# A change to a kernel

A Trainium2 kernel in raw Bass. Each change is traced through the code before it is run; then its result is given, and at the end why.

## The inputs

From the reference program:

~~~python
D_MODEL = 1024
BATCH = 1
SEQ = 128
DEPTH = 2
DEC_BATCH = 1
DEC_SEQ = 128
PAST_LEN = 128
GRID_W = 64
N_HEADS = 4
QK_NOPE = 128
QK_ROPE = 64
V_DIM = 128
Q_LORA = 384
KV_LORA = 256
POOL_W = 512
POOL_GROUPS = 4
POOL_WINDOWS = (2, 4, 8, 16)
POOL_CH = POOL_W // POOL_GROUPS
D_MIX = N_HEADS * V_DIM + POOL_W
D_IN = Q_LORA + KV_LORA + QK_ROPE + POOL_W
D_FF = 2816
N_EXPERTS = 8
TOP_K = 2
D_FF_EXPERT = 3584
N_DENSE = (DEPTH + 1) // 2
N_MOE = DEPTH // 2
ROPE_BASE = 10000.0
EPS = 1e-6
Q_BLOCK = 128
kernel_name = "hymba_mla_pool_prefix_dit_step"
_drawn_inputs = setup_inputs
def setup_inputs(seed: int = 0) -> dict:
    key = jax.random.key(seed)
    ks = iter(jax.random.split(key, 32))
    f32 = jnp.float32
    def nrm(shape, fan_in, mult=1.0):
        return jax.random.normal(next(ks), shape, f32) * (mult * fan_in ** -0.5)
    def gain(shape):
        return 1.0 + 0.02 * jax.random.normal(next(ks), shape, f32)
    return {
        "x_prompt": jax.random.normal(next(ks), (BATCH, SEQ, D_MODEL), f32),
        "x_sample": jax.random.normal(next(ks), (DEC_BATCH, DEC_SEQ, D_MODEL), f32),
        "c": jax.random.normal(next(ks), (DEC_BATCH, D_MODEL), f32),
        "cache_ckv": jax.random.normal(next(ks), (DEC_BATCH, DEPTH, PAST_LEN, KV_LORA), f32),
        "cache_kpe": jax.random.normal(next(ks), (DEC_BATCH, DEPTH, PAST_LEN, QK_ROPE), f32),
        "c_ctx": jax.random.normal(next(ks), (D_MODEL,), f32),
        "norm1_g": gain((DEPTH, D_MODEL)),
        "norm2_g": gain((DEPTH, D_MODEL)),
        "w_ada": nrm((DEPTH, D_MODEL, 6 * D_MODEL), D_MODEL, 0.5),
        "b_ada": 0.02 * jax.random.normal(next(ks), (DEPTH, 6 * D_MODEL), f32),
        "w_in": nrm((DEPTH, D_MODEL, D_IN), D_MODEL),
        "q_norm_g": gain((DEPTH, Q_LORA)),
        "kv_norm_g": gain((DEPTH, KV_LORA)),
        "w_uq": nrm((DEPTH, Q_LORA, N_HEADS * (QK_NOPE + QK_ROPE)), Q_LORA),
        "w_ukv": nrm((DEPTH, KV_LORA, N_HEADS * (QK_NOPE + V_DIM)), KV_LORA),
        "w_pool": nrm((DEPTH, POOL_GROUPS, POOL_CH, POOL_CH), POOL_CH),
        "pool_scale": gain((DEPTH, POOL_W)),
        "w_out": nrm((DEPTH, D_MIX, D_MODEL), D_MIX),
        "ffn_w_gate": nrm((N_DENSE, D_MODEL, D_FF), D_MODEL),
        "ffn_w_up": nrm((N_DENSE, D_MODEL, D_FF), D_MODEL),
        "ffn_w_down": nrm((N_DENSE, D_FF, D_MODEL), D_FF),
        "moe_w_router": nrm((N_MOE, D_MODEL, N_EXPERTS), D_MODEL),
        "moe_w_gate": nrm((N_MOE, N_EXPERTS, D_MODEL, D_FF_EXPERT), D_MODEL),
        "moe_w_up": nrm((N_MOE, N_EXPERTS, D_MODEL, D_FF_EXPERT), D_MODEL),
        "moe_w_down": nrm((N_MOE, N_EXPERTS, D_FF_EXPERT, D_MODEL), D_FF_EXPERT),
        "final_norm_g": gain((D_MODEL,)),
    }
def setup_inputs(seed=0):
    import zlib
    import numpy as np
    out = dict(_drawn_inputs(seed))
    spreads = {}
    factors = {'cache_kpe': 3.466,
     'norm1_g': 2.874,
     'norm2_g': 3.145,
     'q_norm_g': 7.433,
     'kv_norm_g': 2.89,
     'pool_scale': 5.742,
     'final_norm_g': 2.796}
    for name, (base, spread) in spreads.items():
        noise = np.random.default_rng([zlib.crc32(name.encode()), seed]).standard_normal(out[name].shape)
        drawn = base * np.exp(spread * noise) if base else spread * noise
        out[name] = __import__('jax').numpy.asarray(drawn.astype(out[name].dtype))
    for name, factor in factors.items():
        out[name] = (out[name] * factor).astype(out[name].dtype)
    return out
~~~

## The kernel

This version passes the check below. Parts that the changes do not touch are left out, as marked.

~~~python
import numpy as np
import concourse.bass as bass
from concourse import mybir
from contextlib import ExitStack
D = 1024
T = 128
DEPTH = 2
PAST = 128
GRID_W = 64
NH = 4
NOPE = 128
ROPE = 64
# ... lines 13 to 16 left out
NG = len(POOL_WINDOWS)
POOL_W = 512
FF = 2816
# ... lines 20 to 23 left out
KD = D // 128
# ... lines 25 to 27 left out
ADA = 6 * D
ADA_COLS = 512
ADA_ITEMS = ADA // ADA_COLS
FC = 256
FSTEPS = FF // FC
# ... lines 33 to 37 left out
PIECES = 7
# ... lines 39 to 44 left out
C_ID, C_ROT, C_COS, C_SIN, C_TRI, C_IOTA, C_CNT = (128 * i for i in range(7))
C_SEL = C_CNT + NG * 128
C_COLS = C_SEL + 2
V_BADA, V_N1, V_N2 = 0, 96, 112
V_FIN, V_PS, V_QG, V_KG, V_CC, V_C = (128 + i for i in (0, 8, 16, 22, 26, 34))
V_B_ROWS = 42
def constants():
# ... lines 52 to 70 left out
    for g, w in enumerate(POOL_WINDOWS):
        cnt = np.minimum(t + w // 2, T) - np.maximum(t - w // 2, 0)
        out[:, C_CNT + g * 128:C_CNT + (g + 1) * 128] = (1.0 / cnt).astype(np.float32)
    out[0:4, C_SEL:C_SEL + 2] = np.tile(np.eye(2), (2, 1))
# ... lines 75 to 95 stand in the diff
N0 = len(STREAM)
MOE0 = -(-N0 // SLOTS) * SLOTS
PIECE0 = [2 * sum(x[0] not in DIRECT for x in STREAM[:n]) for n in range(N0 + 1)]
MP0 = PIECE0[N0]
def first(kind, l, j):
# ... lines 101 to 106 stand in the diff
for _n, _x in enumerate(STREAM):
    _count[_n % SLOTS] += 16 * TRANSFERS.get(_x[0], 1)
    ARRIVED.append(_count[_n % SLOTS])
MOE_ARRIVED = list(_count)
PER_EXPERT = [len(range(s, E_ITEMS, SLOTS)) for s in range(SLOTS)]
DIRECT_USED = {("cache", 0): 1, ("uq", 0): 2, ("uq", 1): 2, ("ukv", 0): 3, ("pool", 0): 4}
# ... lines 113 to 120 left out
        for what, at in (("g", piece_g(c)), ("u", piece_u(c)), ("d", piece_d(c))):
            if 0 <= 2 * i - at < 4:
                return what, c, (2 * i - at) // 2
def program(nc, ins, consts, y_prompt, y_sample, new_ckv, new_kpe):
# ... lines 125 to 133 left out
    with ctx:
        place_at = [-(-nc.sbuf_base // 32) * 32]
        def sb(name, *shape, dt=f32):
            t = nc.alloc_sbuf_tensor_at(name, list(shape), dt, offset=place_at[0])
            place_at[0] += -(-4 * int(np.prod(shape[1:])) // 32) * 32
            return t
        def sem(name):
            return ctx.enter_context(nc.semaphore(name))
        ring = sb("ring", 128, SLOTS, SLOT)
        high = sb("high", 128, PIECES, PIECE, dt=f32r)
        low = sb("low", 128, PIECES, PIECE, dt=f32r)
        cst = sb("cst", 128, C_COLS)
        xT = sb("xT", 128, KD, N2)
        sq = sb("sq", 128, KD, N2)
        ones = sb("ones", 128, 128)
        vecT = sb("vecT", 128, 128 + V_B_ROWS)
        silu_f = sb("silu_f", 128, KD, 2)
# ... lines 151 to 157 stand in the diff
        stat = sb("stat", 128, 64)
        rt8 = sb("rt8", 128, 2, 8)
        rti = sb("rti", 128, 2, 8, dt=u32)
        oh = sb("oh", 128, 4, 2, NE)
        over = sb("over", 128, 1, dt=i32)
# ... lines 163 to 166 left out
        def view(t, at, *shape):
            a = t[:, at:at + words(*shape)]
            if len(shape) == 1:
                return a
            names = "abcd"[:len(shape)]
            return a.rearrange(f"p ({' '.join(names)}) -> p {' '.join(names)}", **dict(zip(names, shape)))
# ... lines 173 to 184 stand in the diff
        cqT = cut(KQ, N2)
        ckvT = cut(KK, T + T + PAST)
# ... lines 187 to 192 left out
        qq = arena[:, at[0] - (NH + 2) * N2:at[0]]
# ... lines 194 to 216 left out
        ps = ctx.enter_context(nc.psum_tensor("ps", [128, 8, 512], f32))
        in_slot = [sem(f"in_slot{i}") for i in range(SLOTS)]
        high_ready, low_ready, pieces_used, direct_used = (sem(x) for x in ("high_ready", "low_ready", "pieces_used", "direct_used"))
# ... lines 220 to 224 left out
        mrow_ready, modT_done, mod_ready, amod_ready = (sem(x) for x in ("mrow_ready", "modT_done", "mod_ready", "amod_ready"))
# ... lines 226 to 231 left out
        k_ready, v_ready, s_done, nmx_ready, p_ready, pn_ready = (sem(x) for x in ("k_ready", "v_ready", "s_done", "nmx_ready", "p_ready", "pn_ready"))
        pT_done, pT_low_ready, pT_high_ready, o_done, oh_ready, ol_ready = (sem(x) for x in ("pT_done", "pT_low_ready", "pT_high_ready", "o_done", "oh_ready", "ol_ready"))
# ... lines 234 to 245 left out
        ident = cst[:, C_ID:C_ID + 128]
# ... lines 247 to 259 left out
        def raw_piece(n, half):
            kind, _, j = STREAM[n]
# ... lines 262 to 268 left out
        def halves(q, like):
            for t in (high, low):
                a = t[:, q % PIECES, :]
                if len(like.shape) == 4:
                    yield a.rearrange("p (k o n) -> p k o n", k=KD, o=2)
                else:
                    yield a.rearrange("p (k n) -> p k n", k=like.shape[1])
        def free(eng, n):
            kind, l, j = STREAM[n]
            if kind in DIRECT:
# ... lines 279 to 288 stand in the diff
            def by_rows(name):
                return ins[name].rearrange("l (k p) n -> l p k n", p=128)
            w = {x: by_rows(y) for x, y in (("ada", "w_ada"), ("in", "w_in"), ("uq", "w_uq"), ("ukv", "w_ukv"), ("out", "w_out"),
                                            ("gate", "ffn_w_gate"), ("up", "ffn_w_up"), ("down", "ffn_w_down"))}
# ... lines 293 to 298 left out
            sp.dma_start(cst[:, :], consts).then_inc(small_in, 16)
# ... lines 300 to 302 left out
            for n, (kind, l, j) in enumerate(STREAM):
# ... lines 304 to 312 left out
                elif kind == "uq":
                    a, b = ((0, 2), (2, KQ))[j]
                    sp.dma_start(slot(n, b - a, NH * (NOPE + ROPE)), w["uq"][l][:, a:b, :]).then_inc(s, 16)
                elif kind == "ukv":
                    sp.dma_start(slot(n, KK, NH * (NOPE + VD)), w["ukv"][l]).then_inc(s, 16)
                elif kind == "ada":
                    b, half = divmod(j, 2)
                    sp.dma_start(slot(n, KD // 2, ADA_COLS), w["ada"][l][:, half * (KD // 2):(half + 1) * (KD // 2), b * ADA_COLS:(b + 1) * ADA_COLS]).then_inc(s, 16)
                elif kind == "down":
                    k = FC // 128
                    sp.dma_start(slot(n, k, D), w["down"][l // 2][:, j * k:(j + 1) * k, :]).then_inc(s, 16)
                else:
                    a, b = IN_COLS[j] if kind == "in" else (j * 256, (j + 1) * 256)
                    sp.dma_start(slot(n, KD, b - a), w[kind][l if kind in ("in", "out") else l // 2][:, :, a:b]).then_inc(s, 16)
# ... lines 327 to 369 left out
            sp.wait_ge(stored, 16 * (2 + 2 * DEPTH))
        @block.gpsimd
        def _(pool):
# ... lines 373 to 399 left out
        def _(act):
# ... lines 401 to 406 left out
            def upto(q_end):
                for q in range(split[0], min(q_end, MP0)):
                    n = next(n for n in range(N0) if PIECE0[n + 1] > q)
                    half = q - PIECE0[n]
                    if half == 0:
                        act.wait_ge(in_slot[n % SLOTS], ARRIVED[n])
                    if q >= PIECES:
                        act.wait_ge(pieces_used, q - PIECES + 1)
                    raw = raw_piece(n, half)
                    A(next(halves(q, raw)), raw, ACT.Copy).then_inc(high_ready, 1)
                    split[0] = q + 1
            AHEAD = PIECES - 1
            act.wait_ge(vecT_ready, 1)
            A(silu_f[:, :, :].rearrange("p k c -> p c k"), vecT[:, V_CC:V_CC + 2 * KD].rearrange("p (c k) -> p c k", c=2), ACT.Silu).then_inc(silu_ready, 1)
            act.wait_ge(silu_ready, 1)
            A(silu_c[:, :, 0:2], silu_f[:, :, :], ACT.Copy).then_inc(siluh_ready, 1)
# ... lines 423 to 426 left out
                A(rs[:, :], rs[:, :], ACT.Sqrt).then_inc(rt_ready, 1)
            def norm_b(t):
# ... lines 429 to 448 stand in the diff
                A(cqT[:, 0:2, :], ps[:, 1, :], ACT.Copy)
                A(cqT[:, 2, :], ps[:, 2, 0:N2], ACT.Copy)
                A(kpe_raw, ps[:, 2, N2:2 * N2], ACT.Copy)
                step(A(rqk, ps[:, 3, :], ACT.Copy))
                A(sqqk[:, 0:KQ, :], cqT, ACT.Square)
                A(sqqk[:, KQ:, :], rqk, ACT.Square).then_inc(sqqk_ready, 1)
# ... lines 455 to 461 stand in the diff
                A(qpe, ps[:, 3, :], ACT.Copy).then_inc(qraw_ready, 1)
                act.wait_ge(direct_used, 4 * l + DIRECT_USED["ukv", 0])
# ... lines 464 to 475 stand in the diff
                act.wait_ge(direct_used, 4 * l + DIRECT_USED["pool", 0])
                for g in range(NG):
                    last = A(hx[:, NH + g, 0, :], ps[:, 6 + g // 2, (g % 2) * N2:(g % 2 + 1) * N2], ACT.Copy, scale=vecT[:, V_PS + NG * l + g:V_PS + NG * l + g + 1])
                last.then_inc(pooledh_ready, 1)
# ... lines 480 to 485 stand in the diff
                act.wait_ge(kv_out_ready, l + 1)
                act.dma_start(new_ckv[0, l], kv_out[:, l, 0:KL]).then_inc(stored, 16)
# ... lines 488 to 493 stand in the diff
            for c in range(FSTEPS):
                upto(end("gate", 0, c) + AHEAD)
                act.wait_ge(pieces_used, end("gate", 0, c))
                if c >= 2:
                    act.wait_ge(fh_ready, c - 1)
                A(fsg[:, c % 2, :], ps[:, 0, :], ACT.Silu).then_inc(fsg_ready, 1)
                upto(end("up", 0, c) + AHEAD)
                act.wait_ge(fh_ready, c + 1)
# ... lines 502 to 511 stand in the diff
            A(h2[:, 0, 512:1024], ps[:, 1, :], ACT.Copy)
            A(h2[:, 1, 0:512], ps[:, 2, :], ACT.Copy)
            A(h2[:, 1, 512:1024], ps[:, 3, :], ACT.Copy).then_inc(h2_ready, 1)
# ... lines 515 to 517 left out
            A(stat[:, 28:29], stat[:, 0:1], ACT.Copy).then_inc(esg_ready, 1)
            def take_xg(n):
                act.wait_ge(gat_done, n)
                for q in range(2):
                    last = A(xg[:, 0, 4 * q:4 * q + 4, :], ps[:, 6 + q, :].rearrange("p (k t) -> p k t", k=4), ACT.Copy)
                last.then_inc(xgh_ready, 1)
            def take_Y():
                A(Y[:, 0:512], ps[:, 4, :], ACT.Copy)
                A(Y[:, 512:1024], ps[:, 5, :], ACT.Copy).then_inc(Y_ready, 1)
            def experts(rnd):
                take_xg(9 * rnd + 1)
                with act.Fori(0, NE) as e:
                    k = e + NE * rnd
                    done = [0]
                    def upto_e(z):
                        for i in range(done[0], min(z, E_PIECES)):
# ... lines 534 to 537 left out
                            act.wait_ge(pieces_used, k * E_PIECES + (MP0 + i - PIECES + 1))
                            A(high[:, (MP0 + i) % PIECES, :], ring[:, s, half * PIECE:(half + 1) * PIECE], ACT.Copy).then_inc(high_ready, 1)
                            done[0] = i + 1
                    upto_e(AHEAD)
                    act.wait_ge(pieces_used, k * E_PIECES + MP0)
                    take_Y()
                    for c in range(ESTEPS + 1):
                        upto_e((piece_g(c) if c < ESTEPS else piece_d(c - 2)) + 4 + AHEAD)
                        if c:
                            act.wait_ge(ehT_done, k * ESTEPS + c)
                            A(hTm[:, 0, :, :], ps[:, 2, :].rearrange("p (r t) -> p r t", t=128), ACT.Copy).then_inc(ehTh_ready, 1)
                        if c < ESTEPS:
                            act.wait_ge(pieces_used, k * E_PIECES + (MP0 + piece_g(c) + 4))
# ... lines 551 to 554 left out
                act.wait_ge(pieces_used, NE * (rnd + 1) * E_PIECES + MP0)
# ... lines 556 to 563 left out
            for b in range(4):
                A(yout[:, b * 512:(b + 1) * 512], ps[:, 1 + b, :], ACT.Copy).then_inc(y_ready, 1)
        @block.vector
        def _(dve):
# ... lines 568 to 570 left out
            AHEAD = PIECES - 1
            def upto(q_end):
                for q in range(split[0], min(q_end, MP0)):
                    n = next(n for n in range(N0) if PIECE0[n + 1] > q)
                    raw = raw_piece(n, q - PIECE0[n])
                    hi, lo = halves(q, raw)
                    dve.wait_ge(high_ready, q + 1)
                    V.tensor_tensor(lo, raw, hi, ALU.subtract).then_inc(low_ready, 1)
                    split[0] = q + 1
            dve.wait_ge(vecT_done, 1)
            V.tensor_copy(vecT[:, :], ps[:, 0, 0:128 + V_B_ROWS]).then_inc(vecT_ready, 1)
# ... lines 582 to 587 left out
            V.tensor_tensor(silu_c[:, :, 2:4], silu_f[:, :, :], silu_c[:, :, 0:2], ALU.subtract).then_inc(silul_ready, 1)
            dve.wait_ge(vecT_ready, 1)
            def norm_a(t):
                dve.wait_ge(ss_done, t + 1)
                V.tensor_scalar(rs[:, :], ps[:, 0, 0:N2], 1.0 / D, EPS, ALU.mult, ALU.add).then_inc(ms_ready, 1)
# ... lines 593 to 598 left out
                else:
                    step(V.tensor_tensor(hT[:, :, :], xT[:, :, :], rs[:, :].rearrange("p (o t) -> p o t", o=1).to_broadcast([128, KD, N2]), ALU.mult))
            def norm_b(t, halves_too=True):
                l, i = divmod(t, 2)
                for q in range(2):
                    for k in range(4 * q, 4 * q + 4):
                        for b in range(2):
                            x = hT[:, k, b * T:(b + 1) * T]
                            last = V.tensor_scalar(x, x, amod[:, l, i, k, b:b + 1], mod[:, l, 24 * i + k, b:b + 1], ALU.mult, ALU.add)
                    last.then_inc(h_ready, 1)
                if halves_too:
                    for q in range(2):
# ... lines 611 to 634 stand in the diff
                    last = V.scalar_tensor_tensor(x, src(k, b), mod[:, l, 24 * i + 16 + k, b:b + 1], x, ALU.mult, ALU.add)
                if k == KD - 1:
                    last.then_inc(x_ready, 1)
                    dve.wait_ge(x_ready, 2 * l + i + 2)
            def mixer(l):
                dve.wait_ge(direct_used, 4 * l + DIRECT_USED["cache", 0])
                if l:
                    dve.wait_ge(pieces_used, end("down", 0, FSTEPS - 1))
# ... lines 643 to 651 stand in the diff
                if l:
                    dve.wait_ge(pool_ready, l)
# ... lines 654 to 657 left out
                V.tensor_scalar(sqqk[:, 2, :], ps[:, 1, 0:N2], 1.0 / QL, EPS, ALU.mult, ALU.add)
                V.tensor_scalar(sqqk[:, 3, :], ps[:, 1, N2:2 * N2], 1.0 / KL, EPS, ALU.mult, ALU.add).then_inc(msqk_ready, 1)
                dve.wait_ge(kpe_rot_done, l + 1)
                V.tensor_copy(kpeT[:, 0:T], kpe_raw[:, 0:T])
                V.tensor_tensor(kpeT[:, T:2 * T], kpe_raw[:, T:2 * T], cst[:, C_COS:C_COS + T], ALU.mult)
                step(V.tensor_tensor(rope_t[:, 0, :], ps[:, 2, 0:T], cst[:, C_SIN:C_SIN + T], ALU.mult))
                V.tensor_tensor(kpeT[:, T:2 * T], kpeT[:, T:2 * T], rope_t[:, 0, :], ALU.add).then_inc(kpe_ready, 1)
                dve.wait_ge(rtqk_ready, l + 1)
                step(V.reciprocal(sqqk[:, 0:2, :], sqqk[:, 0:2, :]))
                for m in range(KQ):
                    V.scalar_tensor_tensor(cqT[:, m, :], cqT[:, m, :], vecT[:, V_QG + KQ * l + m:V_QG + KQ * l + m + 1], sqqk[:, 0, :], ALU.mult, ALU.mult)
# ... lines 669 to 675 stand in the diff
                V.tensor_tensor(q2[:, :, T:], q2[:, :, T:], cos, ALU.mult)
                step(V.tensor_tensor(rope_t, ps[:, 2, 0:N2].rearrange("p (j t) -> p j t", j=2), sin, ALU.mult))
                V.tensor_tensor(q2[:, :, T:], q2[:, :, T:], rope_t, ALU.add).then_inc(qpe_ready, 1)
                dve.wait_ge(direct_used, 4 * l + DIRECT_USED["ukv", 0])
# ... lines 680 to 685 stand in the diff
                step(V.reduce_max(mx[:, :, 1], ps[:, 4:8, T:3 * T], AX.X))
                V.tensor_scalar(stat[:, 8:16], stat[:, 0:8], -SCALE, None, ALU.mult).then_inc(nmx_ready, 1)
                dve.wait_ge(p_ready, l + 1)
                step(V.reciprocal(stat[:, 16:24], stat[:, 16:24]))
# ... lines 690 to 695 stand in the diff
                dve.wait_ge(pooledh_ready, l + 1)
                for g in range(NG):
                    last = V.scalar_tensor_tensor(hx[:, NH + g, 1, :], ps[:, 6 + g // 2, (g % 2) * N2:(g % 2 + 1) * N2],
                                                  vecT[:, V_PS + NG * l + g:V_PS + NG * l + g + 1], hx[:, NH + g, 0, :], ALU.mult, ALU.subtract)
                last.then_inc(pooledl_ready, 1)
                dve.wait_ge(oh_ready, l + 1)
                for i in range(2):
                    last = V.tensor_tensor(hx[:, 2 * i:2 * i + 2, 1, :], ps[:, 4 + i, :].rearrange("p (h t) -> p h t", h=2), hx[:, 2 * i:2 * i + 2, 0, :], ALU.subtract)
# ... lines 704 to 715 stand in the diff
                dve.wait_ge(pieces_used, end("up", 0, c))
                dve.wait_ge(fsg_ready, c + 1)
                V.tensor_tensor(fh[:, c % 2, :], fsg[:, c % 2, :], ps[:, 1, :], ALU.mult).then_inc(fh_ready, 1)
                dve.wait_ge(fxh_ready, c + 1)
                dve.wait_ge(fh_ready, c + 1)
# ... lines 721 to 736 stand in the diff
            step(V.tensor_copy(lg, ps[:, 4, 0:16].rearrange("p (b e) -> p b e", b=2)))
# ... lines 738 to 751 left out
            V.tensor_tensor(oh[:, 2, :, :], oh[:, 0, :, :], oh[:, 1, :, :], ALU.add).then_inc(sel_ready, 1)
# ... lines 753 to 775 left out
            def place(rnd):
                if rnd:
                    V.tensor_scalar(oh[:, 0, :, :], oh[:, 0, :, :], -128.0, None, ALU.add).then_inc(shift_ready, 1)
# ... lines 779 to 798 left out
            def add_up(done):
                for r, bank in enumerate(COMBINE_BANKS):
                    dve.wait_ge(cmb_done, done + (r + 1))
                    a = acc[:, 2 * r:2 * r + 2, :]
                    V.tensor_tensor(a, a, ps[:, bank, :].rearrange("p (k t) -> p k t", k=2), ALU.add).then_inc(acc_ready, 1)
            def experts(rnd):
                place(rnd)
                take_xg(9 * rnd + 1)
                with dve.Fori(0, NE) as e:
# ... lines 808 to 819 left out
                    for c in range(ESTEPS):
# ... lines 821 to 824 left out
                        dve.wait_ge(pieces_used, k * E_PIECES + (MP0 + piece_u(c) + 4))
                        dve.wait_ge(esg_ready, k * ESTEPS + (c + 2))
                        V.tensor_tensor(hm[:, c % 2, :], sg[:, c % 2, :], ps[:, 1, :], ALU.mult).then_inc(eh_ready, 1)
# ... lines 828 to 843 left out
        def _(pe):
            mm = nc.tensor.matmul
# ... lines 846 to 849 left out
            def piece(q, k):
                pe.wait_ge(low_ready, q + 1)
                return tuple(t[:, q % PIECES, :].rearrange("p (k n) -> p k n", k=k) for t in (high, low))
# ... lines 853 to 857 left out
            for b in range(2):
                for k in range(KD):
                    last = nc.tensor.transpose(ps[:, 1 + 2 * b + k // 4, (k % 4) * 128:(k % 4 + 1) * 128], xin[:, b, k * 128:(k + 1) * 128], ident)
            last.then_inc(xT_done, 1)
            pe.wait_ge(ones_set, 1)
            def norm(t):
# ... lines 864 to 866 left out
                for k in range(KD):
                    last = mm(ps[:, 0, 0:N2], ones[:, :], sq[:, k, :], start=k == 0, stop=k == KD - 1)
# ... lines 869 to 898 stand in the diff
                    if waits and k % 4 == 0:
                        pe.wait_ge(hx_ready, waits + k // 4)
                    xh, xl = hx[:, k, 0, :], hx[:, k, 1, :]
                    mm(out, hi[:, k, :], xh, start=k == 0, stop=False)
                    mm(out, hi[:, k, :], xl, start=False, stop=False)
                    last = mm(out, lo[:, k, :], xh, start=False, stop=k == KD - 1)
                last.then_inc(pieces_used, 1)
            def half_bank(bank, half):
                return ps[:, bank, half * N2:(half + 1) * N2]
            def direct(out, ws, x):
                for k, w in enumerate(ws):
                    last = mm(out, w, x[:, k, :], start=k == 0, stop=k == len(ws) - 1)
                return last
            def mixer(l):
                cache = slot(arrived("cache", l, 0), 3, 128)
# ... lines 914 to 917 left out
                for m in range(3):
                    last = nc.tensor.transpose(ps[:, 3, m * 128:(m + 1) * 128], cache[:, m, :], ident)
# ... lines 920 to 929 stand in the diff
                for m in range(KK):
                    last = mm(ps[:, 1, N2:2 * N2], ones[:, :], sqqk[:, KQ + m, :], start=m == 0, stop=m == KK - 1)
# ... lines 932 to 937 stand in the diff
                w1 = slot(arrived("uq", l, 1), 1, NH * (NOPE + ROPE))
                wq = [w0[:, 0, :], w0[:, 1, :], w1[:, 0, :]]
                for h in range(NH):
                    a = h * (NOPE + ROPE)
                    direct(half_bank(4 + h // 2, h % 2), [w[:, a:a + NOPE] for w in wq], cqT)
# ... lines 943 to 945 left out
                last.then_inc(direct_used, 1)
# ... lines 947 to 957 stand in the diff
                last.then_inc(direct_used, 1)
# ... lines 959 to 961 left out
                for h in range(NH):
                    pp = slice(64 * (h % 2), 64 * (h % 2) + 64)
                    for b, (a, z) in enumerate(((0, T), (T, 3 * T))):
# ... lines 965 to 980 stand in the diff
                    o = half_bank(4 + h // 2, h % 2)
                    vh = slice(h * VD, (h + 1) * VD)
                    mm(o[:, 0:T], v[:, 0, vh], pT[:, h, 0:128], start=True, stop=True)
                    mm(o[:, T:], v[:, 1, vh], pT[:, h, 128:256], start=True, stop=False)
                    last = mm(o[:, T:], v[:, 2, vh], pT[:, h, 256:384], start=False, stop=True)
                last.then_inc(o_done, 1)
# ... lines 987 to 998 stand in the diff
                pe.wait_ge(fx_ready, c + 1)
                for k in range(FC // 128):
                    hi, lo = piece(first("down", 0, c) + k, 1)
                    xh, xl = fx[:, c % 2, k, 0, :], fx[:, c % 2, k, 1, :]
                    for m in range(KD):
                        o = half_bank(2 + m // 2, m % 2)
                        a, z = c == 0 and k == 0 and m % 2 == 0, c == FSTEPS - 1 and k == FC // 128 - 1
                        mc = slice(m * 128, (m + 1) * 128)
                        mm(o, hi[:, 0, mc], xh, start=a, stop=False, skip_group_check=True)
                        mm(o, hi[:, 0, mc], xl, start=False, stop=False, skip_group_check=True)
                        last = mm(o, lo[:, 0, mc], xh, start=False, stop=z, skip_group_check=True)
                    last.then_inc(pieces_used, 1)
            for c in range(FSTEPS):
                for w, kind in enumerate(("gate", "up")):
                    if c:
# ... lines 1014 to 1027 stand in the diff
            for b in range(2):
                for k in range(KD):
                    last = nc.tensor.transpose(ps[:, 2 * b + k // 4, (k % 4) * 128:(k % 4 + 1) * 128], hT[:, k, b * T:(b + 1) * T], ident)
            last.then_inc(h2T_done, 1)
            pe.wait_ge(kv_out_ready, 2)
            for b in range(2):
                for k in range(KD):
                    last = mm(ps[:, 4, b * NE:(b + 1) * NE], hT[:, k, b * T:(b + 1) * T], wr[:, k, :], start=k == 0, stop=k == KD - 1)
# ... lines 1036 to 1057 left out
            def experts(rnd):
# ... lines 1059 to 1067 left out
                with pe.Fori(0, NE) as e:
# ... lines 1069 to 1072 left out
                    def into_hidden(bank, i):
                        for q in range(4):
                            hi, lo = piece_e(i + q, 2)
# ... lines 1076 to 1081 left out
                            last.then_inc(pieces_used, 1)
# ... lines 1083 to 1088 left out
                    def down(c):
                        pe.wait_ge(ehT_ready, k * ESTEPS + (c + 2))
                        for r in range(EC // 128):
                            hi, lo = piece_e(piece_d(c) + r, 1)
# ... lines 1093 to 1099 left out
                            last.then_inc(pieces_used, 1)
# ... lines 1101 to 1128 left out
            pe.wait_ge(h_ready, 2 * 2 * DEPTH + 1)
# ... lines 1130 to 1154 left out
~~~

## The check

Each version is built for the chip and then run in the instruction-level simulator with its race detector on. The run must end, and the outputs must be finite and agree with the reference within bounds. A version can fail by a data race, a semaphore race, a deadlock, NaN or inf, wrong values, a read of memory that it has not written, or a refusal by the build. The simulator fills memory that was never written with NaN and refuses most reads of bytes that still belong to an earlier tile. The race detector takes semaphore waits and drains, with what follows from them, as order. Queue order serves between TensorE's matmuls and transposes, except in the row-tile case below; on another engine it does not order a compute instruction's write after an earlier compute instruction's read, whatever the distance. It also counts as data races, when nothing orders them, two engines on one PSUM bank and 32-partition quadrant, reads included; two matmuls from different row tiles of one tiling mode into one bank and quadrant; and two Pool instructions in which different Q7 cores both read or both write the same 16 partitions, the cores being counted from each operand's start partition. A wait on an engine's compute instruction covers its earlier compute instructions. Most reads of SBUF or PSUM bytes last written under another tensor's name are refused, padding included.

## Change 1, to the kernel above

~~~diff
--- before.py
+++ after.py
@@ -75,21 +75,41 @@
     return out
 DIRECT = ("cache", "uq", "ukv", "pool")
 IN_COLS = ((0, 256), (256, 512), (512, QL + KL + ROPE), (704, 960), (960, 1216))
-ADA_AFTER = {c: c for c in range(FSTEPS)}
+ADA_PLACES = {
+    ("start", 0): ((0, 1, 2, 3), (6, 7), 5),
+    ("latents", 0): ((4, 5, 6), (6, 7), 0),
+    ("softmax", 0): ((7,), (0, 1), 2),
+    ("out", 0): ((8, 9), (6, 7), 5),
+    ("norm2", 0): ((10, 11), (6, 7), 5),
+    ("ffn", 1): ((12,), (6, 6), 7),
+    ("ffn", 3): ((13,), (6, 6), 7),
+    ("ffn", 5): ((14,), (6, 6), 7),
+    ("ffn", 7): ((15,), (6, 6), 7),
+    ("norm1", 1): ((16,), (6, 6), 7),
+    ("latents", 1): ((17, 18), (6, 7), 0),
+    ("softmax", 1): ((19,), (0, 1), 2),
+    ("out", 1): ((20, 21), (6, 7), 5),
+    ("norm2", 1): ((22, 23), (6, 7), 5),
+}
+ADA_PLACE = {m: place for place, (blocks, _, _) in ADA_PLACES.items() for m in blocks}
+assert sorted(ADA_PLACE) == list(range(DEPTH * ADA_ITEMS))
+def blocks_at(*place):
+    return ADA_PLACES[place][0] if place in ADA_PLACES else ()
 def stream():
-    def ada(l, j):
-        return [("ada", l, 2 * j), ("ada", l, 2 * j + 1)]
-    out = [x for j in range(ADA_ITEMS) for x in ada(0, j)]
+    def ada(*place):
+        return [("ada",) + divmod(2 * m + i, 2 * ADA_ITEMS) for m in blocks_at(*place) for i in range(2)]
+    out = ada("start", 0)
     for l in range(DEPTH):
-        out += [("cache", l, 0)] + [("in", l, j) for j in range(5)]
-        out += [("uq", l, 0), ("uq", l, 1), ("ukv", l, 0), ("pool", l, 0)] + [("out", l, j) for j in range(4)]
+        out += [("cache", l, 0)] + ada("norm1", l) + [("in", l, j) for j in range(5)] + ada("latents", l)
+        out += [("uq", l, 0), ("uq", l, 1), ("ukv", l, 0)] + ada("softmax", l) + [("pool", l, 0)]
+        out += [("out", l, 0), ("out", l, 1)] + ada("out", l) + [("out", l, 2), ("out", l, 3)] + ada("norm2", l)
         if l == 0:
             for c in range(FSTEPS):
                 out += [("gate", l, c), ("up", l, c)]
                 if c:
                     out += [("down", l, c - 1)]
-                out += ada(1, c)
-            out += [("down", l, FSTEPS - 1)] + ada(1, FSTEPS)
+                out += ada("ffn", c)
+            out += [("down", l, FSTEPS - 1)]
     return out
 STREAM = stream()
 ITEM = {x: n for n, x in enumerate(STREAM)}
@@ -101,6 +121,10 @@
     return PIECE0[ITEM[kind, l, j]]
 def end(kind, l, j):
     return PIECE0[ITEM[kind, l, j] + 1]
+def ada_first(m):
+    return first("ada", *divmod(2 * m, 2 * ADA_ITEMS))
+def ada_end(m):
+    return ada_first(m) + 4
 TRANSFERS = {"cache": 3}
 _count = [0] * SLOTS
 ARRIVED = []
@@ -151,7 +175,7 @@
         silu_c = sb("silu_c", 128, KD, 4, dt=f32r)
         mod = sb("mod", 128, DEPTH, 48, 2)
         amod = sb("amod", 128, DEPTH, 2, KD, 2)
-        mrow = sb("mrow", 4, ADA_COLS)
+        mrow = sb("mrow", 4, 2, ADA_COLS)
         rs = sb("rs", 128, N2)
         wr = sb("wr", 128, KD, NE)
         kv_out = sb("kv_out", 128, DEPTH, KL + ROPE)
@@ -173,12 +197,12 @@
         hx = sb("hx", 128, KD, 2, N2, dt=f32r)
         hid = sb("hid", 128, 2 * NH * 3 * 128)
         arena_at = place_at[0]
-        arena = sb("arena", 128, 9344)
+        arena = sb("arena", 128, 9216)
         assert place_at[0] <= nc.sbuf_usable_end, (place_at[0], nc.sbuf_usable_end)
         at = [0]
         def cut(*shape):
             at[0] += words(*shape)
-            assert at[0] <= 9344, at[0]
+            assert at[0] <= 9216, at[0]
             return view(arena, at[0] - words(*shape), *shape)
         xin = view(arena, 0, 2, D)
         vrow = view(arena, 2 * D, 2, 128)
@@ -279,10 +303,10 @@
                 eng.wait_ge(direct_used, 4 * l + DIRECT_USED[kind, j])
             else:
                 eng.wait_ge(low_ready, PIECE0[n + 1])
-        def rows_bank(l, j):
-            return 6 + j % 2 if l == 0 else 6
-        def turned_bank(l):
-            return 5 if l == 0 else 7
+        def mod_rows_of(m):
+            return ps[0:4, ADA_PLACES[ADA_PLACE[m]][1][m % 2], :]
+        def mod_turned(m):
+            return ps[:, ADA_PLACES[ADA_PLACE[m]][2], 0:8]
         block = ctx.enter_context(nc.Block())
         @block.sync
         def _(sp):
@@ -429,20 +453,22 @@
                 for q in range(2):
                     act.wait_ge(h_ready, 2 * t + q + 1)
                     A(hx[:, 4 * q:4 * q + 4, 0, :], hT[:, 4 * q:4 * q + 4, :], ACT.Copy).then_inc(hxh_ready, 1)
-            def take_rows(l, j):
-                m = l * ADA_ITEMS + j
-                act.wait_ge(pieces_used, end("ada", l, 2 * j + 1))
-                if m:
-                    act.wait_ge(modT_done, m)
-                A(mrow[:, :], ps[0:4, rows_bank(l, j), :], ACT.Copy).then_inc(mrow_ready, 1)
+            def take_rows(m):
+                act.wait_ge(pieces_used, ada_end(m))
+                if m >= 2:
+                    act.wait_ge(modT_done, m - 1)
+                A(mrow[:, m % 2, :], mod_rows_of(m), ACT.Copy).then_inc(mrow_ready, 1)
             norm_a(0)
-            for j in range(ADA_ITEMS):
-                upto(end("ada", 0, 2 * j + 1) + AHEAD)
-                take_rows(0, j)
+            for m in blocks_at("start", 0):
+                upto(ada_end(m) + AHEAD)
+                take_rows(m)
             def mixer(l):
                 if l:
-                    upto(first("in", l, 0) + AHEAD)
+                    upto(PIECE0[ITEM["cache", l, 0]] + AHEAD)
                     norm_a(2 * l)
+                    for m in blocks_at("norm1", l):
+                        upto(ada_end(m))
+                        take_rows(m)
                 norm_b(2 * l)
                 upto(end("in", l, 2) + AHEAD)
                 act.wait_ge(pieces_used, end("in", l, 2))
@@ -455,7 +481,9 @@
                 upto(end("in", l, 4) + AHEAD)
                 act.wait_ge(msqk_ready, l + 1)
                 A(sqqk[:, 0:2, :], sqqk[:, 2:4, :], ACT.Sqrt).then_inc(rtqk_ready, 1)
-                upto(end("in", l, 4) + PIECES)
+                for m in blocks_at("latents", l):
+                    upto(ada_end(m))
+                    take_rows(m)
                 act.wait_ge(direct_used, 4 * l + DIRECT_USED["uq", 0])
                 A(qT[:, 0:2, :], ps[:, 4, :], ACT.Copy)
                 A(qT[:, 2:4, :], ps[:, 5, :], ACT.Copy)
@@ -464,12 +492,15 @@
                 for h, b in enumerate((4, 5, 3, 1)):
                     last = A(kT[:, h, :], ps[:, b, 0:3 * 128], ACT.Copy)
                 last.then_inc(k_ready, 1)
+                upto(PIECE0[ITEM["ukv", l, 0]] + PIECES)
                 act.wait_ge(nmx_ready, l + 1)
                 for h in range(NH):
                     for b, (a, z) in enumerate(((0, T), (T, 3 * T))):
                         last = A(p[:, h, a:z], ps[:, 4 + h, a:z], ACT.Exp, bias=stat[:, 8 + 2 * h + b:9 + 2 * h + b],
                                  scale=SCALE, accum_out=stat[:, 16 + 2 * h + b:17 + 2 * h + b])
                 last.then_inc(p_ready, 1)
+                for m in blocks_at("softmax", l):
+                    take_rows(m)
                 act.wait_ge(pT_done, l + 1)
                 A(pT[:, 0, :], ps[:, 1, 0:3 * 128], ACT.Copy)
                 A(pT[:, 1, :], ps[:, 2, 0:3 * 128], ACT.Copy).then_inc(pT_low_ready, 1)
@@ -480,6 +511,9 @@
                 act.wait_ge(o_done, l + 1)
                 A(hx[:, 0:2, 0, :], ps[:, 4, :].rearrange("p (h t) -> p h t", h=2), ACT.Copy)
                 A(hx[:, 2:4, 0, :], ps[:, 5, :].rearrange("p (h t) -> p h t", h=2), ACT.Copy).then_inc(oh_ready, 1)
+                for m in blocks_at("out", l):
+                    upto(ada_end(m) + AHEAD)
+                    take_rows(m)
                 upto(end("out", l, 3) + AHEAD)
                 act.wait_ge(kv_outT_done, l + 1)
                 A(kv_out[:, l, :], ps[:, 4, 0:KL + ROPE], ACT.Copy).then_inc(kv_out_ready, 1)
@@ -488,6 +522,9 @@
                 act.dma_start(new_kpe[0, l], kv_out[:, l, KL:KL + ROPE]).then_inc(stored, 16)
                 upto(end("out", l, 3) + PIECES)
                 norm_a(2 * l + 1)
+                for m in blocks_at("norm2", l):
+                    upto(ada_end(m))
+                    take_rows(m)
                 if l == 0:
                     norm_b(1)
             mixer(0)
@@ -502,10 +539,9 @@
                 if c >= 2:
                     act.wait_ge(pieces_used, end("down", 0, c - 2))
                 A(fx[:, c % 2, :, 0, :], fh[:, c % 2, :].rearrange("p (k t) -> p k t", t=N2), ACT.Copy).then_inc(fxh_ready, 1)
-                upto(end("ada", 1, 2 * c + 1) + AHEAD)
-                take_rows(1, c)
-            upto(end("ada", 1, 2 * FSTEPS + 1) + AHEAD)
-            take_rows(1, FSTEPS)
+                for m in blocks_at("ffn", c):
+                    upto(ada_end(m) + AHEAD)
+                    take_rows(m)
             mixer(1)
             act.wait_ge(h2T_done, 1)
             A(h2[:, 0, 0:512], ps[:, 0, :], ACT.Copy)
@@ -611,24 +647,24 @@
                         dve.wait_ge(hxh_ready, 2 * t + q + 1)
                         x = slice(4 * q, 4 * q + 4)
                         V.tensor_tensor(hx[:, x, 1, :], hT[:, x, :], hx[:, x, 0, :], ALU.subtract).then_inc(hx_ready, 1)
-            def take_mod(l, j):
-                dve.wait_ge(modT_done, l * ADA_ITEMS + j + 1)
+            def take_mod(m):
+                l, j = divmod(m, ADA_ITEMS)
+                dve.wait_ge(modT_done, m + 1)
                 bias = vecT[:, V_BADA + 48 * l + 4 * j:V_BADA + 48 * l + 4 * j + 4].rearrange("p (m o) -> p m o", o=1).to_broadcast([128, 4, 2])
-                V.tensor_tensor(mod[:, l, 4 * j:4 * j + 4, :], ps[:, turned_bank(l), 0:8].rearrange("p (m c) -> p m c", c=2), bias, ALU.add).then_inc(mod_ready, 1)
-            def take_amod(l):
-                dve.wait_ge(mod_ready, (l + 1) * ADA_ITEMS)
-                for i, (sc, vg) in enumerate(((8, V_N1), (32, V_N2))):
-                    g = vecT[:, vg + KD * l:vg + KD * (l + 1)].rearrange("p (m o) -> p m o", o=1).to_broadcast([128, KD, 2])
-                    last = V.scalar_tensor_tensor(amod[:, l, i, :, :], mod[:, l, sc:sc + KD, :], 1.0, g, ALU.add, ALU.mult)
-                last.then_inc(amod_ready, 1)
-                dve.wait_ge(amod_ready, l + 1)
+                V.tensor_tensor(mod[:, l, 4 * j:4 * j + 4, :], mod_turned(m).rearrange("p (m c) -> p m c", c=2), bias, ALU.add).then_inc(mod_ready, 1)
+            def take_amod(l, i):
+                dve.wait_ge(mod_ready, l * ADA_ITEMS + 6 * i + 4)
+                sc, vg = ((8, V_N1), (32, V_N2))[i]
+                g = vecT[:, vg + KD * l:vg + KD * (l + 1)].rearrange("p (m o) -> p m o", o=1).to_broadcast([128, KD, 2])
+                V.scalar_tensor_tensor(amod[:, l, i, :, :], mod[:, l, sc:sc + KD, :], 1.0, g, ALU.add, ALU.mult).then_inc(amod_ready, 1)
+                dve.wait_ge(amod_ready, 2 * l + i + 1)
             norm_a(0)
-            for j in range(ADA_ITEMS):
-                upto(end("ada", 0, 2 * j + 1) + AHEAD)
-                if j:
-                    take_mod(0, j - 1)
-            take_mod(0, ADA_ITEMS - 1)
-            take_amod(0)
+            for m in blocks_at("start", 0):
+                upto(ada_end(m) + AHEAD)
+                if m:
+                    take_mod(m - 1)
+            take_mod(blocks_at("start", 0)[-1])
+            take_amod(0, 0)
             def residual(l, i, k, src):
                 for b in range(2):
                     x = xT[:, k, b * T:(b + 1) * T]
@@ -643,9 +679,13 @@
                 V.tensor_copy(ckvT[:, :, 2 * T:], ps[:, 3, 0:2 * PAST].rearrange("p (k t) -> p k t", k=KK))
                 V.tensor_copy(kpeT[:, 2 * T:], ps[:, 3, 2 * PAST:3 * PAST]).then_inc(cacheT_ready, 1)
                 if l:
-                    upto(first("in", l, 0) + AHEAD)
+                    upto(PIECE0[ITEM["cache", l, 0]] + AHEAD)
                     norm_a(2 * l)
                 norm_b(2 * l)
+                if blocks_at("norm1", l):
+                    upto(end("in", l, 0) + AHEAD)
+                    for m in blocks_at("norm1", l):
+                        take_mod(m)
                 upto(end("in", l, 4) + AHEAD)
                 dve.wait_ge(pieces_used, end("in", l, 4))
                 dve.wait_ge(pads_set, 1)
@@ -669,7 +709,9 @@
                 for m in range(KK):
                     last = V.scalar_tensor_tensor(ckvT[:, m, 0:N2], rqk[:, m, :], vecT[:, V_KG + KK * l + m:V_KG + KK * l + m + 1], sqqk[:, 1, :], ALU.mult, ALU.mult)
                 last.then_inc(qkvn_ready, 1)
-                upto(end("in", l, 4) + PIECES)
+                for m in blocks_at("latents", l):
+                    upto(ada_end(m))
+                    take_mod(m)
                 dve.wait_ge(qpe_rot_done, l + 1)
                 cos, sin = (cst[:, a:a + T].rearrange("p (o t) -> p o t", o=1).to_broadcast([128, 2, T]) for a in (C_COS, C_SIN))
                 q2 = qpe
@@ -680,6 +722,7 @@
                 for i, b in enumerate((0, 6, 7)):
                     last = V.tensor_copy(v[:, i, :], ps[:, b, :])
                 last.then_inc(v_ready, 1)
+                upto(PIECE0[ITEM["ukv", l, 0]] + 4)
                 dve.wait_ge(s_done, l + 1)
                 mx = stat[:, 0:8].rearrange("p (h b) -> p h b", b=2)
                 V.reduce_max(mx[:, :, 0], ps[:, 4:8, 0:T], AX.X)
@@ -690,6 +733,9 @@
                 ri = stat[:, 16:24].rearrange("p (h b) -> p h b", b=2)
                 V.tensor_tensor(p[:, :, 0:T], p[:, :, 0:T], ri[:, :, 0:1].to_broadcast([128, NH, T]), ALU.mult)
                 V.tensor_tensor(p[:, :, T:], p[:, :, T:], ri[:, :, 1:2].to_broadcast([128, NH, 2 * T]), ALU.mult).then_inc(pn_ready, 1)
+                for m in blocks_at("softmax", l):
+                    take_mod(m)
+                upto(PIECE0[ITEM["ukv", l, 0]] + PIECES)
                 dve.wait_ge(pT_done, l + 1)
                 V.tensor_copy(pT[:, 2, :], ps[:, 3, 0:3 * 128])
                 V.tensor_copy(pT[:, 3, :], ps[:, 0, 0:3 * 128]).then_inc(pT_high_ready, 1)
@@ -704,12 +750,24 @@
                 last.then_inc(ol_ready, 1)
                 for j in range(4):
                     upto(end("out", l, j) + AHEAD)
+                    if j == 2:
+                        for m in blocks_at("out", l)[:-1]:
+                            take_mod(m)
                     dve.wait_ge(pieces_used, end("out", l, j))
                     for m in (2 * j, 2 * j + 1):
                         residual(l, 0, m, lambda k, b: ps[:, k // 2, (k % 2) * N2 + b * T:(k % 2) * N2 + (b + 1) * T])
+                for m in blocks_at("out", l)[-1:]:
+                    take_mod(m)
+                take_amod(l, 1)
                 upto(end("out", l, 3) + PIECES)
                 norm_a(2 * l + 1)
                 norm_b(2 * l + 1, l == 0)
+                for m in blocks_at("norm2", l):
+                    upto(ada_end(m))
+                if l == 0:
+                    upto(end("gate", 0, 0))
+                for m in blocks_at("norm2", l):
+                    take_mod(m)
             mixer(0)
             for c in range(FSTEPS):
                 upto(end("up", 0, c) + AHEAD)
@@ -721,16 +779,15 @@
                 V.tensor_tensor(fx[:, c % 2, :, 1, :], fh[:, c % 2, :].rearrange("p (k t) -> p k t", t=N2), fx[:, c % 2, :, 0, :], ALU.subtract).then_inc(fx_ready, 1)
                 if c:
                     upto(end("down", 0, c - 1) + AHEAD)
-                    take_mod(1, c - 1)
-                upto(end("ada", 1, 2 * c + 1) + AHEAD)
+                    for m in blocks_at("ffn", c - 1):
+                        take_mod(m)
+                for m in blocks_at("ffn", c):
+                    upto(ada_end(m) + AHEAD)
             upto(end("down", 0, FSTEPS - 1) + AHEAD)
             dve.wait_ge(pieces_used, end("down", 0, FSTEPS - 1))
             for k in range(KD):
                 residual(0, 1, k, lambda k, b: ps[:, 2 + k // 2, (k % 2) * N2 + b * T:(k % 2) * N2 + (b + 1) * T])
-            take_mod(1, FSTEPS - 1)
-            upto(end("ada", 1, 2 * FSTEPS + 1) + AHEAD)
-            take_mod(1, FSTEPS)
-            take_amod(1)
+            take_amod(1, 0)
             mixer(1)
             dve.wait_ge(logits_done, 1)
             lg = stat[:, 32:48].rearrange("p (b e) -> p b e", b=2)
@@ -869,30 +926,30 @@
                 last.then_inc(ss_done, 1)
             norm(0)
             pe.wait_ge(silul_ready, 1)
-            def mod_rows(l, j):
-                m = l * ADA_ITEMS + j
-                if m >= 2 - l:
-                    pe.wait_ge(mrow_ready, m - 1 + l)
+            def mod_rows(m):
+                if m >= 2:
+                    pe.wait_ge(mrow_ready, m if len(set(ADA_PLACES[ADA_PLACE[m]][1])) == 1 else m - 1)
                 for q in range(4):
-                    hi, lo = piece(first("ada", l, 2 * j) + q, 2)
+                    hi, lo = piece(ada_first(m) + q, 2)
                     for i in range(2):
                         for w in (hi, lo):
                             k = 2 * q + i
-                            last = mm(ps[0:4, rows_bank(l, j), :], silu_c[:, k, :], w[:, i, :], start=q == 0 and i == 0 and w is hi, stop=q == 3 and i == 1 and w is lo)
+                            last = mm(mod_rows_of(m), silu_c[:, k, :], w[:, i, :], start=q == 0 and i == 0 and w is hi, stop=q == 3 and i == 1 and w is lo)
                     last.then_inc(pieces_used, 1)
-            def turn_mod(l, j):
-                m = l * ADA_ITEMS + j
+            def turn_mod(m):
                 pe.wait_ge(mrow_ready, m + 1)
                 if m:
                     pe.wait_ge(mod_ready, m)
                 for q in range(4):
-                    last = mm(ps[:, turned_bank(l), 2 * q:2 * q + 2], mrow[:, q * 128:(q + 1) * 128], cst[0:4, C_SEL:C_SEL + 2], start=True, stop=True)
+                    last = mm(mod_turned(m)[:, 2 * q:2 * q + 2], mrow[:, m % 2, q * 128:(q + 1) * 128], cst[0:4, C_SEL:C_SEL + 2], start=True, stop=True)
                 last.then_inc(modT_done, 1)
-            for j in range(ADA_ITEMS):
-                mod_rows(0, j)
-                if j:
-                    turn_mod(0, j - 1)
-            turn_mod(0, ADA_ITEMS - 1)
+            def modulation(blocks):
+                for m in blocks:
+                    mod_rows(m)
+                    if m != blocks[0]:
+                        turn_mod(m - 1)
+            modulation(blocks_at("start", 0))
+            turn_mod(blocks_at("start", 0)[-1])
             def project(out, q, x, waits=None):
                 hi, lo = piece(q, KD)
                 for k in range(KD):
@@ -920,10 +977,14 @@
                 last.then_inc(direct_used, 1)
                 if l:
                     norm(2 * l)
+                modulation(blocks_at("norm1", l))
                 for i, (bank, half) in enumerate(((1, 0), (1, 1), (2, 0), (3, 0), (3, 1), (2, 1), (4, 0), (4, 1), (5, 0), (5, 1))):
                     if i == 3:
                         pe.wait_ge(cacheT_ready, l + 1)
                     project(half_bank(bank, half), first("in", l, 0) + i, None, (4 * l + 1) if i == 0 else None)
+                    if i == 1:
+                        for m in blocks_at("norm1", l)[-1:]:
+                            turn_mod(m)
                 pe.wait_ge(sqqk_ready, l + 1)
                 for m in range(KQ):
                     mm(ps[:, 1, 0:N2], ones[:, :], sqqk[:, m, :], start=m == 0, stop=m == KQ - 1)
@@ -932,6 +993,8 @@
                 last.then_inc(ssqk_done, 1)
                 rot = cst[:, C_ROT:C_ROT + 128]
                 mm(ps[:, 2, 0:T], rot, kpe_raw[:, T:], start=True, stop=True).then_inc(kpe_rot_done, 1)
+                pe.wait_ge(mod_ready, blocks_at("latents", l)[0])
+                modulation(blocks_at("latents", l))
                 pe.wait_ge(qkvn_ready, l + 1)
                 pe.wait_ge(u_ready, l + 1)
                 w0 = slot(arrived("uq", l, 0), 2, NH * (NOPE + ROPE))
@@ -947,11 +1010,13 @@
                 pe.wait_ge(qraw_ready, l + 1)
                 pe.wait_ge(kpe_ready, l + 1)
                 q2 = qpe
+                turn_mod(blocks_at("latents", l)[-1])
                 mm(ps[:, 2, 0:N2], rot, q2[:, :, T:], start=True, stop=True).then_inc(qpe_rot_done, 1)
                 w = slot(arrived("ukv", l, 0), KK, NH * (NOPE + VD))
                 for h, b in enumerate((4, 5, 3, 1)):
                     direct(ps[:, b, 0:3 * 128], [w[:, k, h * 256:h * 256 + NOPE] for k in range(KK)], ckvT)
                 wv = w.rearrange("p k (h n) -> p k h n", h=NH)
+                pe.wait_ge(mod_ready, blocks_at("latents", l)[-1] + 1)
                 for i, b in enumerate((0, 6, 7)):
                     for k in range(KK):
                         last = mm(ps[:, b, :], ckvT[:, k, i * 128:(i + 1) * 128], wv[:, k, :, NOPE:], start=k == 0, stop=k == KK - 1)
@@ -965,16 +1030,20 @@
                         mm(ps[:, 4 + h, a:z], qT[:, h, b * T:(b + 1) * T], kT[:, h, a:z], start=True, stop=False)
                         last = mm(ps[:, 4 + h, a:z], q2[pp, h // 2, b * T:(b + 1) * T], kpeT[pp, a:z], start=False, stop=True)
                 last.then_inc(s_done, 1)
-                pe.wait_ge(pn_ready, l + 1)
-                for h, b in enumerate((1, 2, 3, 0)):
-                    for i in range(3):
-                        last = nc.tensor.transpose(ps[:, b, i * 128:(i + 1) * 128], p[:, h, i * 128:(i + 1) * 128], ident)
-                last.then_inc(pT_done, 1)
+                modulation(blocks_at("softmax", l))
+                turn_mod(blocks_at("softmax", l)[-1])
+                pe.wait_ge(p_ready, l + 1)
                 pe.wait_ge(pool_ready, l + 1)
                 wp = slot(arrived("pool", l, 0), NG, 128)
                 for g in range(NG):
                     last = mm(half_bank(6 + g // 2, g % 2), wp[:, g, :], poolT[:, g, :], start=True, stop=True)
                 last.then_inc(direct_used, 1)
+                pe.wait_ge(pn_ready, l + 1)
+                pe.wait_ge(mod_ready, blocks_at("softmax", l)[-1] + 1)
+                for h, b in enumerate((1, 2, 3, 0)):
+                    for i in range(3):
+                        last = nc.tensor.transpose(ps[:, b, i * 128:(i + 1) * 128], p[:, h, i * 128:(i + 1) * 128], ident)
+                last.then_inc(pT_done, 1)
                 pe.wait_ge(pT_low_ready, l + 1)
                 pe.wait_ge(pT_high_ready, l + 1)
                 for h in range(NH):
@@ -987,12 +1056,18 @@
                 pe.wait_ge(pooledl_ready, l + 1)
                 pe.wait_ge(ol_ready, l + 1)
                 for m in range(KD):
-                    project(half_bank(m // 2, m % 2), first("out", l, 0) + m, None)
+                    if m == 4:
+                        modulation(blocks_at("out", l))
+                    project(half_bank(m // 2, m % 2), first("out", l, m // 2) + m % 2, None)
+                turn_mod(blocks_at("out", l)[-1])
                 for m in range(KK):
                     nc.tensor.transpose(ps[:, 4, m * 128:(m + 1) * 128], ckvT[:, m, 0:T], ident)
                 nc.tensor.transpose(ps[:, 4, KL:KL + ROPE], kpe_raw[0:ROPE, 0:T], ident[0:ROPE, 0:ROPE]).then_inc(kv_outT_done, 1)
                 pe.wait_ge(x_ready, 2 * l + 2)
                 norm(2 * l + 1)
+                modulation(blocks_at("norm2", l))
+                if l:
+                    turn_mod(blocks_at("norm2", l)[-1])
             mixer(0)
             pe.wait_ge(kv_out_ready, 1)
             def ffn_down(c):
@@ -1014,14 +1089,16 @@
                         pe.wait_ge((fsg_ready, fh_ready)[w], c)
                     for m in range(2):
                         project(half_bank(w, m), first(kind, 0, c) + m, None, 3 if c == 0 and w == 0 and m == 0 else None)
+                    if c == 0 and w == 0:
+                        turn_mod(blocks_at("norm2", 0)[-1])
+                if c == 1:
+                    pe.wait_ge(mod_ready, blocks_at("norm2", 0)[-1] + 1)
                 if c:
                     ffn_down(c - 1)
-                    turn_mod(1, c - 1)
-                mod_rows(1, c)
+                    for m in blocks_at("ffn", c - 1):
+                        turn_mod(m)
+                modulation(blocks_at("ffn", c))
             ffn_down(FSTEPS - 1)
-            turn_mod(1, FSTEPS - 1)
-            mod_rows(1, FSTEPS)
-            turn_mod(1, FSTEPS)
             mixer(1)
             pe.wait_ge(h_ready, 2 * 3 + 2)
             pe.wait_ge(router_in, 16)
~~~

### Trace

Step 1, the hunks in order.
- The tables: `ADA_PLACES` spreads 24 modulation blocks over places, each with row banks and a turned bank. `stream()` reorders the weight items to suit.
- `ada_first` and `ada_end`: four pieces per block.
- `mrow` becomes [4, 2, 512]; the arena goes from 9344 to 9216 words.
- `mod_rows_of` and `mod_turned` give PSUM views in banks 6/7, 0/1, and 5, 0, 2 or 7.
- ACT: `take_rows(m)` waits on `pieces_used` and `modT_done`, writes `mrow[:, m % 2]`, and is called at start, norm1, latents, softmax, out, norm2 and ffn.
- DVE: `take_mod(m)` waits on `modT_done`; `take_amod(l, i)` is split in two; several `upto` calls move.
- PE: `mod_rows`, `turn_mod` and the new `modulation(blocks)` are called in the mixer and the ffn. The pool matmuls move before the transposes of p.

Step 2, space. `mrow` grows from 2048 to 4096 bytes per partition and the arena shrinks by 512 bytes, a net growth of 1536 bytes. The starting total is not printed, nor are all the `cut` calls, so the sum cannot be formed. Both limits are asserted at build. Nothing printed shows them violated.

Step 3, operands. `mrow[:, m % 2, q * 128:(q + 1) * 128]` is 4 partitions by 128, as before. `mod_turned(m)[:, 2*q:2*q+2]` is a 2-column PSUM slice, and each matmul has `start=True, stop=True`. These are legal for TensorE. `mrow` is written by `take_rows` under its own name, and `turn_mod` waits `mrow_ready >= m + 1` before reading it.

Step 4, the start place, blocks 0 to 3. Is each bank protected?
- `mod_rows(0)` writes bank 6 and `mod_rows(1)` bank 7, with no wait. `turn_mod(0)` waits `mrow_ready >= 1` and writes bank 5.
- `mod_rows(2)` waits `mrow_ready >= 1`, so bank 6 has been read. `mod_rows(3)` waits `mrow_ready >= 2`, so bank 7 has been read.
- `turn_mod(1)` waits `mod_ready >= 1`, which protects bank 5.
- ACT writes `mrow[:, 0]` for block 2 after `modT_done >= 1`, so `turn_mod(0)` has read that half.

Progress on DVE: `upto(ada_end(m) + AHEAD)` precedes `take_mod(m - 1)`. At m=1 it makes low pieces up to 14. PE needs 8 of them before `turn_mod(0)`. DVE lags one block behind, matching the lag in `modulation`. `take_mod(3)` comes after the loop, and PE's `turn_mod(3)` comes after its loop. This place runs through.

Step 5, `take_amod(0, 0)` waits `mod_ready >= 4` and reads `mod[:, 0, 8:16]`, which blocks 2 and 3 write. The shift in `norm_b(0)` uses `mod[:, 0, 0:8]`, from blocks 0 and 1. Both are ready.

Step 6, piece numbers into mixer 0. Start takes 4 blocks × 4 = 16 pieces, 0 to 15. `cache` is in `DIRECT` and takes none, and norm1 of layer 0 has no blocks. The five `in` items take 10 pieces, 16 to 25, so `end("in", 0, 4)` = 26. The latents blocks follow at once: block 4 holds 26 to 29, block 5 holds 30 to 33, block 6 holds 34 to 37.

Step 7, bank safety at latents 0. PE runs `pe.wait_ge(mod_ready, 4)` and then `mod_rows(4)`, which waits `mrow_ready >= 3`; block 2's rows have left bank 6. Block 5 waits `mrow_ready >= 4` for bank 7. Bank 0 was last read by `norm_a(0)` on DVE, before the `hx_ready` on which the first `project` waited. The banks are ordered here.

Step 8, progress at latents 0. Can DVE supply every piece that PE needs before the turn on which DVE waits?
- DVE earlier ran `upto(end("in", l, 4) + AHEAD)` = `upto(32)`, with AHEAD = 7 − 1 = 6. Pieces 0 to 31 have low halves, and `low_ready` reaches 32.
- It then runs through `qkvn_ready` and enters `for m in blocks_at("latents", l): upto(ada_end(m)); take_mod(m)`.
- At m=4, `upto(30)` does nothing because `split[0]` is already 32. `take_mod(4)` waits `modT_done >= 5`.
- The fifth `modT_done` comes from `turn_mod(4)`.
- PE runs `modulation((4, 5, 6))`: `mod_rows(4)`, no turn since `m != blocks[0]` is false; then `mod_rows(5)`, and only after it `turn_mod(4)`.
- `mod_rows(5)` calls `piece(30 + q, 2)`, which waits `low_ready >= 31, 32, 33, 34` for q = 0 to 3. The first two are met; the third needs 33 while the count is 32.
- The low half of piece 32 would come from DVE's `upto(ada_end(5))` = `upto(34)`, which stands after `take_mod(4)` in the same loop.

So PE waits for `low_ready` 33, DVE waits for `modT_done` 5, and each stands behind the other on an in-order queue.

Step 9, can another line break the cycle? ACT runs `upto(30)`, `take_rows(4)` and then `upto(34)`, so high halves 32 and 33 can be made once `pieces_used` reaches 30; that supplies no low half. The removed DVE line `upto(end("in", l, 4) + PIECES)` stood at this spot, and even it would reach only `low_ready` 33, one short of 34. DVE's lines 654 to 657 are left out. The printed calls show no `upto` beyond 32 before the latents loop, and `low_ready` is printed as incremented only by DVE's `upto`. PE's reorder window does not help: the Trainium skill's TensorE page allows only weight loads to be pulled ahead, with matmuls in program order, and the wait stands in the stream before `turn_mod(4)`.

Step 10, the other places, briefly.
- Softmax and norm1 have one block each, so the turn follows without a second block's pieces.
- At norm2, DVE runs `upto(ada_end(m))` for all blocks before any `take_mod`.
- At out, DVE makes low pieces at j=2 with AHEAD past `end("out", l, 2)`. The two ada blocks lie before `("out", l, 2)`, so all their pieces are ready before `take_mod(8)`.
- Latents 1, blocks 17 and 18, repeats the pattern of step 8: 6 pieces made, 8 needed before `turn_mod(17)`.

Only the latents place interleaves the wait with the supply.

Step 11, weighing. The cycle of step 8 rests on counts fixed by program order and is met on every schedule, in the first mixer. No earlier race was found in the start place, and the space question of step 2 stays open with no sign of a violation. The forecast is that the simulation stops with PE at `low_ready` 33, DVE at `modT_done` 5, and the other engines held behind them.

Verdict before the run: it deadlocks (chance of passing: 4 in 100).

### Result

The version deadlocked.

~~~text
DeadlockException: Deadlock detected!
simulate(): machine quiescent with 45 timeline(s) still parked — deadlock:
  core 0 I-1110: parked on SemWait { wait: SyncWait { sync_type: semaphore, id: 135, ant_name: Some("u_ready"), wait_mode: sem_ge_imm, wait_value: Some(2), wait_reg: None }, receive_overhead_ns: 35 }
  core 0 I-1266: parked on SemWait { wait: SyncWait { sync_type: semaphore, id: 109, ant_name: Some("pieces_used"), wait_mode: sem_ge_imm, wait_value: Some(34), wait_reg: None }, receive_overhead_ns: 4 }
  core 0 I-139: parked on SemWait { wait: SyncWait { sync_type: semaphore, id: 108, ant_name: Some("low_ready"), wait_mode: sem_ge_imm, wait_value: Some(34), wait_reg: None }, receive_overhead_ns: 0 }
[cut]
~~~

## Trying a fix

Step 8's cycle: `pieces_used` 34 is ACT's `take_rows(5)`. `low_ready` 34 is likely SP's `free`; PE's 33 falls in the cut. `u_ready` 2 likely follows. Norm2 repeats it: `norm_b(1)` waits for `hxh_ready` behind `take_rows(11)`, needing `low_ready` 66 against 65. Supply each place's low halves first.

~~~diff
--- before.py
+++ after.py
@@ -712,4 +712,5 @@
                 for m in blocks_at("latents", l):
                     upto(ada_end(m))
+                for m in blocks_at("latents", l):
                     take_mod(m)
                 dve.wait_ge(qpe_rot_done, l + 1)
@@ -762,7 +763,7 @@
                 upto(end("out", l, 3) + PIECES)
                 norm_a(2 * l + 1)
-                norm_b(2 * l + 1, l == 0)
                 for m in blocks_at("norm2", l):
                     upto(ada_end(m))
+                norm_b(2 * l + 1, l == 0)
                 if l == 0:
                     upto(end("gate", 0, 0))
~~~

At latents, DVE reaches `low_ready` 38 first; ACT's high halves need only `take_rows(4)` and `take_rows(5)`, neither needing a new `take_mod`. At norm2, `upto(66)` follows `norm_a(1)`, so PE can run block 10 and ACT can make piece 65; `norm_b(1)` then meets ACT's. Layer 1 repeats both counts. The ffn and out counts close. The risks are a PSUM race that the deadlock hid, and slot counts in left-out lines. Chance of passing: 80 in 100.

The patched version passed the check.

The pass bears out the patched order, though neither hunk ran alone and the patched version was not run on a chip. The patch cures both cycles. `take_mod(4)` now stands behind the lows of all three latents blocks, and `norm_b` behind norm2's. That `low_ready` 34 is SP's and that `u_ready` 2 follows are guesses at left-out lines. Layer 1 repeats the cycle at latents; at its norm2 only the count repeats, as `norm_b` skips `hxh_ready` there.

## Why change 1 failed

The code gives the rule: before a wait, an in-order stream has to supply all of its own output that the wait's producer consumes before it signals. Before the change, DVE's loop over layer 0's blocks ran `upto` through block j plus `AHEAD` before `take_mod` of block j - 1, and no block stood between layer 0's `norm_a(1)` and `norm_b(1)`. At norm2 the rule covers a wait through a third engine. A chip would hang too.

The trace in hindsight. The forecast was right, and step 8 decided it.

Step 10 is false in "Only the latents place interleaves the wait with the supply". At norm2 of layer 0 DVE's `upto(end("out", l, 3) + PIECES)` makes 7 of the 8 ada pieces. DVE then waits on `hxh_ready` inside `norm_b`, before its ada `upto`, while ACT holds `norm_b(1)` behind `take_rows(11)`. By the code that is a second deadlock, which the first run did not reach; the patched version moves DVE's ada `upto` ahead of `norm_b`.

Step 9 could not see lines 654 to 657; the stop at this place shows that they did not supply the missing pieces. The run also closes step 2's space doubt, since the build went through.

To carry over. When blocks are software-pipelined over several in-order engines, count for each place the pieces made before an engine waits on block m, and compare them with what the producer of that wait consumes first, here block m + 1 as well. Do this count for every engine's call order at each place, including a wait on another engine's later step such as `hxh_ready`.
